# A change to a kernel

A Trainium2 kernel in raw Bass. Each change is traced through the code before it is run; then its result is given, and at the end why.

## The inputs

From the reference program:

~~~python
D_MODEL = 1024
BATCH = 1
SEQ = 1024
DEPTH = 1
N_META = 16
CHUNK = 128
HGRN_HEADS = 4
HGRN_HEAD_DIM = 128
HGRN_WIDTH = HGRN_HEADS * HGRN_HEAD_DIM
CONV_GROUPS = 4
CONV_WIDTH_CH = 512
CONV_K = 3
MIX_WIDTH = HGRN_WIDTH + CONV_WIDTH_CH
IN_PROJ_WIDTH = 4 * HGRN_WIDTH + 3 * CONV_WIDTH_CH
N_EXPERTS = 64
TOP_K = 8
EXPERT_FF = 256
SHARED_FF = 256
ROUTED_SCALE = 2.5
EXPERT_BLOCK = 128
EPS = 1e-6
kernel_name = 'hymba_hgrn2_shortconv_moe'
_drawn_inputs = setup_inputs
def setup_inputs(seed: int = 0) -> dict:
    key = jax.random.key(seed)
    ks = jax.random.split(key, 20)
    nrm = jax.random.normal
    return {
        'x': nrm(ks[0], (BATCH, SEQ, D_MODEL), jnp.float32),
        'meta_tokens': nrm(ks[1], (N_META, D_MODEL), jnp.float32),
        'norm_mix_g': 1.0 + 0.02 * nrm(ks[2], (DEPTH, D_MODEL), jnp.float32),
        'w_in': nrm(ks[3], (DEPTH, D_MODEL, IN_PROJ_WIDTH), jnp.float32) * D_MODEL ** -0.5,
        'lb_table': 0.5 * nrm(ks[4], (DEPTH + 1, HGRN_WIDTH), jnp.float32),
        'hgrn_norm_g': 1.0 + 0.02 * nrm(ks[5], (DEPTH, HGRN_WIDTH), jnp.float32),
        'conv_w': nrm(ks[6], (DEPTH, CONV_K, CONV_WIDTH_CH), jnp.float32) * CONV_K ** -0.5,
        'conv_norm_g': 1.0 + 0.02 * nrm(ks[7], (DEPTH, CONV_WIDTH_CH), jnp.float32),
        'w_out': nrm(ks[8], (DEPTH, MIX_WIDTH, D_MODEL), jnp.float32) * MIX_WIDTH ** -0.5,
        'norm_ffn_g': 1.0 + 0.02 * nrm(ks[9], (DEPTH, D_MODEL), jnp.float32),
        'w_router': nrm(ks[10], (DEPTH, D_MODEL, N_EXPERTS), jnp.float32) * D_MODEL ** -0.5,
        'router_bias': 0.01 * nrm(ks[11], (DEPTH, N_EXPERTS), jnp.float32),
        'w_gate_e': nrm(ks[12], (DEPTH, N_EXPERTS, D_MODEL, EXPERT_FF), jnp.float32) * D_MODEL ** -0.5,
        'w_up_e': nrm(ks[13], (DEPTH, N_EXPERTS, D_MODEL, EXPERT_FF), jnp.float32) * D_MODEL ** -0.5,
        'w_down_e': nrm(ks[14], (DEPTH, N_EXPERTS, EXPERT_FF, D_MODEL), jnp.float32) * EXPERT_FF ** -0.5,
        'w_gate_s': nrm(ks[15], (DEPTH, D_MODEL, SHARED_FF), jnp.float32) * D_MODEL ** -0.5,
        'w_up_s': nrm(ks[16], (DEPTH, D_MODEL, SHARED_FF), jnp.float32) * D_MODEL ** -0.5,
        'w_down_s': nrm(ks[17], (DEPTH, SHARED_FF, D_MODEL), jnp.float32) * SHARED_FF ** -0.5,
        'norm_final_g': 1.0 + 0.02 * nrm(ks[18], (D_MODEL,), jnp.float32),
    }
def setup_inputs(seed=0):
    import zlib
    import numpy as np
    out = dict(_drawn_inputs(seed))
    spreads = {}
    factors = {}
    for name, (base, spread) in spreads.items():
        noise = np.random.default_rng([zlib.crc32(name.encode()), seed]).standard_normal(out[name].shape)
        drawn = base * np.exp(spread * noise) if base else spread * noise
        out[name] = __import__('jax').numpy.asarray(drawn.astype(out[name].dtype))
    for name, factor in factors.items():
        out[name] = (out[name] * factor).astype(out[name].dtype)
    return out
~~~

## The kernel

This version passes the check below. Parts that the changes do not touch are left out, as marked.

~~~python
import itertools
import concourse.bass as bass
from concourse import mybir
from contextlib import ExitStack
F32 = mybir.dt.float32
F32R = mybir.dt.float32r
I32 = mybir.dt.int32
ALU = mybir.AluOpType
ACT = mybir.ActivationFunctionType
P = 128
D = 1024
KT = D // P
T = 1024
TT = T // P
META = 16
ALL = META + T
HEADS = 4
HW = HEADS * P
E_N = 64
TOPK = 8
FF = 256
EPS = 1e-6
LEVELS = [64, 32, 16, 8, 4, 2, 1]
CAP = 160
CAP1 = CAP - P
# ... lines 26 to 32 stand in the diff
ROUTED_SCALE = 2.5
COL_Q, COL_F, COL_I, COL_GB, COL_CV = 0, HW, 2 * HW, 3 * HW, 5 * HW
# ... lines 35 to 37 left out
        self.engine, self.sem, self.base, self.k = engine, sem, 0, 0
# ... lines 39 to 44 left out
        self.steps, self.base, self.k = steps, i * steps + self.start, 0
    def leave(self, turns):
        assert self.k == self.steps, (self.k, self.steps)
        self.base, self.k = self.start + turns * self.steps, 0
def bcast(ap, n):
    return ap.rearrange("p (a o) -> p a o", o=1).to_broadcast([ap.shape[0], ap.shape[1], n])
def shared(nc, tensors):
    with ExitStack() as ctx:
        return [ctx.enter_context(nc.sbuf_tensor(name, shape, F32R)) for name, shape in tensors]
def setup(nc, ctx, ins, K):
    def sb(name, shape, dt=F32):
# ... lines 56 to 76 stand in the diff
    w_in = ins["w_in"].rearrange("l (p t) n -> p (l t) n", t=KT)
    x = ins["x"].rearrange("b (j p) n -> p (b j) n", p=P)
    def keep(name, shape, dt=F32):
        return ctx_out.enter_context(nc.sbuf_tensor(name, shape, dt))
    (WI0,) = shared(nc, (("wi_high", [P, KT, HW]),))
    K.G = keep("G", [P, HEADS, T])
    (WI1,) = shared(nc, (("wi_low", [P, KT, HW]),))
    K.QO = keep("QO", [P, HEADS, T])
    K.V = K.place[:, 0:HEADS * ALL].rearrange("p (c t) -> p c t", t=ALL)
    K.ng = keep("ng", [P, 2, HEADS])
    with ExitStack() as ctx:
        def sb(name, shape, dt=F32):
            return ctx.enter_context(nc.sbuf_tensor(name, shape, dt))
        def ps(name, shape):
            return ctx.enter_context(nc.psum_tensor(name, shape, F32))
        sem = lambda n: ctx.enter_context(nc.semaphore(n))
# ... lines 93 to 113 left out
        WS = [[chunk(m[:, k, :]) for k in two] for two, m in (((2, 3), K.WF), ((0, 1), K.WQ))]
        WC = [[chunk(m[:, k, :]) for k in range(2)] for m in (K.WF, WLO)]
# ... lines 116 to 122 stand in the diff
        names = ("Z", "EZ", "SG", "KK", "BB", "QS", "QE", "DK", "KE", "KTS", "VC", "ST", "SCT")
        used = (HEADS + 1) * ALL + T
        placed = (6 * KT * FF - used) // HW
# ... lines 126 to 130 left out
        rest = K.place[:, used + placed * HW:]
# ... lines 132 to 134 left out
        Z, EZ, SG, KK, BB, QS, QE, DK, KE, KTS, VC, ST, SCT = (tile(k, n) for k, n in enumerate(names))
# ... lines 136 to 140 left out
        bank = [ps(f"bank{i}", [P, 512]) for i in range(2)]
# ... lines 142 to 149 left out
        s_xs, s_tr = sem("x_scaled"), sem("x_transposed")
# ... lines 151 to 163 left out
        blank, fill = xs[0], xs[1][:, 0:2 * CAP].rearrange("p (c w) -> p c w", w=2)
# ... lines 165 to 180 left out
        AHEAD = (2 * KT, 3 * KT // 2)
# ... lines 182 to 191 left out
        def _(sp):
# ... lines 193 to 199 left out
            for k in range(2):
                sp.dma_start(K.wi[:, 4 * k:4 * k + 4, :], w_in[:, 4 * k:4 * k + 4, COL_I:COL_I + HW]).then_inc(s_wi[k], 16)
# ... lines 202 to 227 left out
        def _(pool):
# ... lines 229 to 253 left out
            for l, half in enumerate(LEVELS):
                n = 64 // half
                m = masks[:, l, :].rearrange("p (h b r) -> p h b r", h=HEADS, r=half)
                pool.affine_select(out=m, in_=m, compare_op=ALU.is_ge, fill=0.0, base=0,
                                   pattern=[[0, HEADS], [-2 * half, n], [0, half]], channel_multiplier=1).then_inc(s_cst0, 1)
                pool.wait_ge(s_cst0, 3 + l)
                pool.affine_select(out=m, in_=m, compare_op=ALU.is_ge, fill=0.0, base=half - 1,
                                   pattern=[[0, HEADS], [2 * half, n], [0, half]], channel_multiplier=-1).then_inc(s_cst, 1)
# ... lines 262 to 310 left out
        def _(pe):
# ... lines 312 to 315 left out
            def turned(c):
                n = rows_of(c)
                pe.wait_ge(s_xs, c + 1)
                if c >= 2:
                    pe.wait_ge(s_ev, c - 1)
                rows = xs[c % 2][0:n, :].rearrange("p (k t) -> p t k", t=KT)
                for t in range(KT):
                    last = pe.transpose(pt[2 * (c % 2) + t // 4][:, t % 4, 0:n], rows[:, t, :], K.ident[0:n, 0:n])
                last.then_inc(s_tr, 1)
            def values(j):
# ... lines 326 to 328 left out
                for t in range(KT):
                    if j == 0 and t % 2 == 0:
                        pe.wait_ge(s_wsl, t // 2 + 1)
                    if j == TT:
                        out, rows = bank[j % 2][0:META, :], [m[:, t, 0:META] for m in (K.XH, K.XL)]
                    else:
                        out, rows = bank[j % 2][:, :], [m[:, t, META + j * P:META + j * P + P] for m in (K.XH, K.XL)]
# ... lines 336 to 381 left out
            def turn(hh, r, ahead):
                i = hh * 2 + r
                NS = len(LEVELS) + 1
                def level(l):
# ... lines 386 to 391 left out
                    else:
# ... lines 393 to 395 left out
                        W = WW[l % 2]
                        for h in range(HEADS):
                            late = W[:, h, :].rearrange("p (b z r) -> p b z r", z=2, r=half)[:, :, 1, :]
# ... lines 399 to 643 left out
        def _(dve):
            step = Chain(dve, s_d)
            tt, ts, stt = nc.vector.tensor_tensor, nc.vector.tensor_scalar, nc.vector.scalar_tensor_tensor
# ... lines 647 to 718 left out
            def gate(n):
# ... lines 720 to 760 left out
            def turn(i, ahead):
# ... lines 762 to 775 left out
                def keep_scores(l):
# ... lines 777 to 779 left out
                    _, late = halves(SCT[:, :, :], half)
# ... lines 781 to 830 left out
def phase_out_route(nc, ins, K, xn2_d, acc_d, tbl_d):
# ... lines 832 to 834 left out
    with ExitStack() as ctx:
        def sb(name, shape, dt=F32):
            return ctx.enter_context(nc.sbuf_tensor(name, shape, dt))
        def ps(name, shape):
            return ctx.enter_context(nc.psum_tensor(name, shape, F32))
        sem = lambda n: ctx.enter_context(nc.semaphore(n))
        wo = sb("wo", [P, KT, D])
        wds = K.SW[:, 4 * D:6 * D].rearrange("p (f n) -> p f n", f=2)
        gffn = K.SW[:, 6 * D:7 * D]
        H = [K.SW[:, 7 * D:8 * D], sb("H1", [P, D])[:, :]] + K.slot
        NH = len(H)
# ... lines 846 to 848 left out
        X2 = [work[:, (2 + i) * D:(3 + i) * D] for i in range(2)]
# ... lines 850 to 852 left out
        tail = K.place[:, 2 * HEADS * ALL + 3 * D:]
        wr = tail[:, 0:KT * E_N].rearrange("p (t n) -> p t n", t=KT)
        bias = tail[:, KT * E_N:(KT + 1) * E_N]
        sh = sb("sh", [P, 2 * TT])
        SC, BI, RE, MK, MS, GT, SL = (sb(n, [P, E_N]) for n in ("SC", "BI", "RE", "MK", "MS", "GT", "SL"))
        T1, trash = (K.SW[:, 8 * D + k * E_N:8 * D + (k + 1) * E_N] for k in range(2))
        e0 = sb("e0", [P, E_N])
        m8, s8 = sb("m8", [P, TOPK]), sb("s8", [P, TOPK])
# ... lines 861 to 880 stand in the diff
        gub = ps("gub", [P, 4, P])
        sm = ps("sm", [P, 4 * E_N])
        s_w, s_ws = sem("router_in"), sem("shared_in")
        s_wo, s_c = [sem(f"wo_in{i}") for i in range(2)], sem("gffn_in")
        s_h = [sem(f"h_in{i}") for i in range(NH)]
        s_k0, s_k = sem("patterns_cleared"), sem("patterns_set")
        s_sig, s_ag, s_ix = sem("sigmoids"), sem("slots_written"), sem("indices_ready")
        s_sq, s_ms, s_rt = sem("squares"), sem("mean_squares"), sem("roots")
        s_y, s_op, s_h2 = sem("mixed"), sem("out_projected"), sem("residual_added")
        s_s2, s_r2, s_x2 = sem("squares_summed2"), sem("root2"), sem("xn2_ready")
        s_t2, s_e2 = sem("xn2_turned"), sem("xn2_kept")
        s_xw = [sem(f"xn2_written{i}") for i in range(2)]
        s_lg, s_sc, s_mk, s_ga, s_rk, s_sl = (sem(n) for n in ("logits", "scores_r", "chosen", "gates_r", "ranks", "ranks_read"))
        s_pay, s_sca, s_ti = sem("payload"), sem("table_scattered"), sem("table_in")
        s_gu, s_sg, s_hs, s_yd, s_a = (sem(n) for n in ("shared_gate_up", "sig_shared", "hidden_shared", "shared_out", "acc_tile"))
        s_ao = K.s_ao
        s_all, s_ct, s_row, s_er = sem("all_chosen"), sem("counted"), sem("item_rows"), sem("experts_row")
        s_tx, s_tp, s_pre = sem("rest_repeated"), sem("table_turned"), sem("first_weights_in")
        s_d = sem("dve_steps2")
        block = ctx.enter_context(nc.Block())
# ... lines 901 to 907 stand in the diff
        K.rows_kept = 16 * (TT - len(SLOT_TILES))
        def gu_of(j):
            return ms[0] if j == TT - 2 else gub
# ... lines 911 to 913 left out
        def _(sp):
            for k in range(2):
                sp.dma_start(wo[:, :, 512 * k:512 * k + 512], w_out[:, :, 512 * k:512 * k + 512]).then_inc(s_wo[k], 16)
            sp.dma_start(H[0], x[:, 0, :]).then_inc(s_h[0], 16)
            sp.dma_start(gffn[:, :], ins["norm_ffn_g"].to_broadcast([P, D])).then_inc(s_c, 16)
            sp.dma_start(wr, ins["w_router"].rearrange("l (p t) n -> p (l t) n", t=KT)).then_inc(s_w, 16)
            sp.dma_start(bias, ins["router_bias"].to_broadcast([P, E_N])).then_inc(s_w, 16)
            for j in range(1, NH):
                sp.dma_start(H[j], x[:, j, :]).then_inc(s_h[j], 16)
# ... lines 923 to 925 left out
            def write_acc(j):
                sp.wait_ge(s_a, j + 1)
                sp.dma_start(accv[:, j, :], H[j % NH]).then_inc(s_ag if j in SLOT_TILES else s_ao, 16)
            for j in range(TT):
                if j >= 5:
                    write_acc(j - 5)
                    if j - 5 + NH < TT:
                        sp.wait_ge(s_ao, 16 * (j - 4))
                        sp.dma_start(H[j - 5], x[:, j - 5 + NH, :]).then_inc(s_h[j - 5], 16)
                sp.wait_ge(s_x2, j + 1)
                sp.dma_start(xn2v[:, j, :], X2[j % 2]).then_inc(s_xw[j % 2], 16)
# ... lines 937 to 945 left out
            sp.wait_ge(s_pre, 16 * 5)
# ... lines 947 to 953 stand in the diff
            pool.iota(pidx[:, :], [[0, 1]], base=-E_N, channel_multiplier=1, allow_small_or_imprecise_dtypes=True).then_inc(s_k, 1)
# ... lines 955 to 968 stand in the diff
                    pool.indirect_dma_start(tbl_d, bass.IndirectOffsetOnAxis(ap=si[:, j * TOPK + k:j * TOPK + k + 1], axis=0),
# ... lines 970 to 972 left out
            pool.indirect_dma_start(tbl.rearrange("i c w -> i (c w)"), None, tbl_rows,
# ... lines 974 to 983 stand in the diff
            done = {"turn": 0, "down": 0}
# ... lines 985 to 992 left out
            def project(j, half, part):
# ... lines 994 to 999 left out
                rows = slice(j * P, j * P + P)
# ... lines 1001 to 1006 left out
            def turn(j):
                pe.wait_ge(s_x2, j + 1)
                if j:
# ... lines 1010 to 1016 stand in the diff
                done["turn"] += 1
# ... lines 1018 to 1026 left out
            def ranks(j):
                if j == 0:
                    pe.wait_ge(s_k, N_SET)
# ... lines 1030 to 1033 left out
                last.then_inc(s_rk, 1)
            def hidden_free(j):
                if j == 0:
                    pe.wait_ge(s_ws, 48)
                else:
                    pe.wait_ge(s_hs, j if gu_of(j) is gub and gu_of(j - 1) is gub else j - 1)
# ... lines 1040 to 1043 left out
            def hidden_part(j, part):
# ... lines 1045 to 1048 left out
                if part == 3:
                    last.then_inc(s_gu, 1)
# ... lines 1051 to 1092 left out
            pe.matmul(sm[:, 2 * E_N:3 * E_N], K.ones[:, :], MS[:, :], start=True, stop=True).then_inc(s_ct, 1)
# ... lines 1094 to 1096 left out
            pe.matmul(op[0][0:1, 0:ITEMS], exf[0:ITEMS, :], K.ident[0:ITEMS, 0:ITEMS], start=True, stop=True).then_inc(s_er, 1)
            hidden_free(TT - 1)
# ... lines 1099 to 1112 stand in the diff
            down(TT - 1)
        @block.scalar
        def _(act):
# ... lines 1116 to 1126 left out
            def keep(j):
                act.wait_ge(s_t2, j + 1)
                for k in range(2):
                    last = act.copy(K.xT[:, 4 * k:4 * k + 4, j * P:j * P + P], td[k][:, :, :])
                last.then_inc(s_e2, 1)
            def row_squares(j):
# ... lines 1133 to 1135 left out
                act.activation(junk, H[j % NH], ACT.Square, accum_out=sh[:, j:j + 1]).then_inc(s_s2, 1)
                act.wait_ge(s_s2, j + 1)
                act.activation(sh[:, TT + j:TT + j + 1], sh[:, j:j + 1], ACT.Sqrt, bias=K.eps[:, 0:1], scale=1.0 / D).then_inc(s_r2, 1)
            def score(j):
# ... lines 1140 to 1142 left out
                act.activation(SC[:, :], sm[:, 0:E_N], ACT.Sigmoid).then_inc(s_sc, 1)
            def shared_sigmoid(j):
                act.wait_ge(s_gu, j + 1)
                if j:
                    act.wait_ge(s_hs, j)
                act.activation(sgs[:, :, :], gu_of(j)[:, 0:2, :], ACT.Sigmoid).then_inc(s_sg, 1)
# ... lines 1149 to 1176 left out
        def _(dve):
            step = Chain(dve, s_d)
            tt, ts, stt = nc.vector.tensor_tensor, nc.vector.tensor_scalar, nc.vector.scalar_tensor_tensor
            def mix(j):
# ... lines 1181 to 1193 left out
                tt(K.QO[:, :, cols], K.QO[:, :, cols], G[:, :, cols], ALU.mult).then_inc(s_y, 1)
            def residual(j):
                dve.wait_ge(s_h[j % NH], 16 * (j // NH + 1))
                for half in range(2):
                    dve.wait_ge(s_op, 2 * j + half + 1)
                    cols = slice(512 * half, 512 * half + 512)
                    tt(H[j % NH][:, cols], H[j % NH][:, cols], op[half][:, :], ALU.add).then_inc(s_h2, 1)
            def normed(j):
                if j == 0:
                    dve.wait_ge(s_c, 16)
                dve.wait_ge(s_r2, j + 1)
                step(nc.vector.reciprocal(sh[:, TT + j:TT + j + 1], sh[:, TT + j:TT + j + 1]))
# ... lines 1206 to 1214 stand in the diff
                    dve.wait_ge(s_k, N_SET)
                    step(nc.vector.memset(lowi[E_N:, :], 0.0))
                    step(ts(rowc[E_N:, :], pidx[E_N:, :], 1.0, None, ALU.add))
# ... lines 1218 to 1227 left out
            def place(j):
                dve.wait_ge(s_rk, j + 1)
# ... lines 1230 to 1244 left out
            def shared_hidden(j):
# ... lines 1246 to 1250 left out
                tt(hs_of(j)[:, :, :], sgs[:, :, :], gu[:, 2:4, :], ALU.mult).then_inc(s_hs, 1)
            def accumulate(j):
                for half in range(2):
                    dve.wait_ge(s_yd, 2 * j + half + 1)
                    cols = slice(512 * half, 512 * half + 512)
                    last = tt(H[j % NH][:, cols], H[j % NH][:, cols], td[half][:, :, :].rearrange("p a n -> p (a n)"), ALU.add)
                last.then_inc(s_a, 1)
# ... lines 1258 to 1265 stand in the diff
                if j >= LAG + 1:
                    shared_hidden(j - LAG - 1)
# ... lines 1268 to 1291 left out
            step(ts(rowi[:, :], rw[0:ITEMS, :], float(TABLE_ROWS - 1), None, ALU.min))
            step(ts(exf, tex, float(E_N - 1), lowi[:, 0:1], ALU.min, ALU.add))
            dve.sem_inc(s_row, 1)
# ... lines 1295 to 1303 stand in the diff
            accumulate(TT - 3)
# ... lines 1305 to 1323 stand in the diff
def expert_weights(ins):
    return (ins["w_gate_e"].rearrange("l e (p t) f -> p (l e) t f", t=KT),
            ins["w_up_e"].rearrange("l e (p t) f -> p (l e) t f", t=KT),
            ins["w_down_e"].rearrange("l e (f p) n -> p (l e) f n", p=P))
def phase_experts(nc, ins, K, xn2_d, acc_d, out):
    weights = expert_weights(ins)
    WR = K.WR
    with ExitStack() as ctx:
        def sb(name, shape, dt=F32):
            return ctx.enter_context(nc.sbuf_tensor(name, shape, dt))
        def ps(name, shape):
            return ctx.enter_context(nc.psum_tensor(name, shape, F32))
        sem = lambda n: ctx.enter_context(nc.semaphore(n))
# ... lines 1337 to 1343 stand in the diff
        HH = [sb(f"hidh{i}", [P, 2, P], F32R) for i in two]
# ... lines 1345 to 1368 stand in the diff
        A = [sb(f"A{j}", [P, D]) for j in range(TT)]
        junk = [sb(f"junkf{i}", [P, D]) for i in two]
        ss, rt = sb("ssf", [P, TT]), sb("rtf", [P, TT])
        gf = sb("gf", [P, D])
        s_a = [sem(f"acc_in{j}") for j in range(4)]
# ... lines 1374 to 1382 stand in the diff
        def _(sp):
            def load(n, q, matrices):
                e = sp.value_load(K.expert[0:1, bass.ds(n, 1)], min_val=0, max_val=E_N - 1)
                for k in matrices:
# ... lines 1387 to 1389 left out
                        sp.sem_inc(turn["sp"], 1)
                        sp.wait_ge(s_yr, n - 1)
                        sp.sem_inc(turn["sp"], 1)
                    elif k == 0:
                        sp.wait_ge(s_gu, n * 2 - 2)
                        sp.sem_inc(turn["sp"], 1)
# ... lines 1396 to 1403 left out
            sp.dma_start(gf[:, :], ins["norm_final_g"].rearrange("(o n) -> o n", o=1).to_broadcast([P, D])).then_inc(s_gf, 16)
# ... lines 1405 to 1411 left out
            sp.sem_inc(turn["sp"], 1)
# ... lines 1413 to 1418 left out
                sp.dma_start(outv[:, j, :], A[j][:, :]).then_inc(s_out, 16)
            sp.wait_ge(s_out, 16 * TT)
# ... lines 1421 to 1444 stand in the diff
                pool.wait_ge(s_si, n * 2 + 2)
                pool.sem_inc(turn["pool"], 1)
                pool.wait_ge(s_yk, n + 2)
                pool.sem_inc(turn["pool"], 1)
                pool.indirect_dma_start(acc_q, bass.IndirectOffsetOnAxis(ap=si[q][1][:, :], axis=0), YF[q][:, :], None,
                                        compute_op=ALU.add,
                                        bounds_check=QUARTERS * T - 1, oob_is_err=False).then_inc(s_ad, 16)
# ... lines 1452 to 1456 left out
            def turn_(i, q, ahead):
                n = i * 2 + q
# ... lines 1459 to 1488 stand in the diff
                turn_(0, q, 2)
            with pool.Fori(1, last) as i:
                for q in two:
                    turn_(i, q, 2)
            for q in two:
# ... lines 1494 to 1518 stand in the diff
                for k in two:
                    if f == 0:
# ... lines 1521 to 1528 stand in the diff
                pe.wait_ge(s_yk, n + 1)
                pe.wait_ge(s_dlo, n + 1)
# ... lines 1531 to 1537 left out
            def down(q, n, g):
# ... lines 1539 to 1541 left out
                for f in two:
                    hh, hl = HH[q][:, f, :], HL[q][:, f, :]
                    pe.matmul(yp[g][:, :], hh, high[:, f, cols], start=(f == 0), stop=False)
                    pe.matmul(yp[g][:, :], hh, low[:, f, cols], start=False, stop=False)
                    last = pe.matmul(yp[g][:, :], hl, high[:, f, cols], start=False, stop=(f == 1))
                last.then_inc(s_y, 1)
# ... lines 1548 to 1576 stand in the diff
                for q in two:
                    turn_(i, q, 2)
            turn_(last, 0, 2)
# ... lines 1580 to 1582 left out
        def _(act):
            act.sem_inc(s_ya, 2)
            act.sem_inc(s_yk, 1)
            def high_down(q, n, loads):
# ... lines 1587 to 1599 stand in the diff
            def evict_rest(q, n):
# ... lines 1601 to 1604 left out
            def evict(q, n, g):
                act.wait_ge(s_y, n * 2 + (g + 4))
                act.activation(YE[q][:, 512 * g:512 * g + 512], yp[g][:, :], ACT.Copy, scale=gt[q][0][:, 0:1]).then_inc(s_ya, 1)
            def turn_(i, q, ahead):
                n = i * 2 + q
                if ahead >= 1:
                    high_down(q, n, i + 1)
# ... lines 1612 to 1635 stand in the diff
                for q in two:
                    turn_(i, q, 2)
            turn_(last, 0, 2)
# ... lines 1639 to 1641 left out
            for j in range(TT):
# ... lines 1643 to 1649 left out
                act.activation(rt[:, j:j + 1], ss[:, j:j + 1], ACT.Sqrt, bias=K.eps[:, 0:1], scale=1.0 / D).then_inc(s_r, 1)
        @block.vector
# ... lines 1652 to 1657 stand in the diff
            def hidden(f, q, n):
                dve.wait_ge(s_ss, n * 2 + f + 1)
                step(tt(SS[:, f, :], SS[:, f, :], gu[f][:, 0, :], ALU.mult))
                if f == 0:
                    dve.wait_ge(s_y, n * 2 + 1)
                step(tt(HF[q][:, f, :], SS[:, f, :], gu[f][:, 1, :], ALU.mult))
                dve.sem_inc(s_gk, 1)
                step(nc.vector.tensor_copy(HH[q][:, f, :], HF[q][:, f, 0:P]))
# ... lines 1666 to 1675 stand in the diff
            with dve.Fori(0, last) as i:
# ... lines 1677 to 1684 left out
            for j in range(TT):
# ... lines 1686 to 1688 left out
                nc.vector.scalar_tensor_tensor(A[j][:, :], A[j][:, :], rt[:, j:j + 1], gf[:, :], ALU.mult, ALU.mult).then_inc(s_o, 1)
def build(nc, ins, out):
    xn2_d = nc.dram_tensor("xn2_rows", (T + CAP, D), F32, kind="Internal").ap()
# ... lines 1692 to 1696 left out
    K = Kept()
    with ExitStack() as ctx:
        setup(nc, ctx, ins, K)
        with ExitStack() as wide:
            (K.XH,) = shared(nc, (("xT_high", [P, KT, ALL]),))
            K.xT = wide.enter_context(nc.sbuf_tensor("xT", [P, KT, ALL], F32))[:, :, 0:T]
            with ExitStack() as mix:
                (K.XL,) = shared(nc, (("xT_low", [P, KT, ALL]),))
                K.SW = mix.enter_context(nc.sbuf_tensor("SW", [P, KT * ALL], F32))
# ... lines 1706 to 1724 left out
~~~

## The check

Each version is built for the chip and then run in the instruction-level simulator with its race detector on. The run must end, and the outputs must be finite and agree with the reference within bounds. A version can fail by a data race, a semaphore race, a deadlock, NaN or inf, wrong values, a read of memory that it has not written, or a refusal by the build. The simulator fills memory that was never written with NaN and refuses most reads of bytes that still belong to an earlier tile. The race detector takes semaphore waits and drains, with what follows from them, as order. Queue order serves between TensorE's matmuls and transposes, except in the row-tile case below; on another engine it does not order a compute instruction's write after an earlier compute instruction's read, whatever the distance. It also counts as data races, when nothing orders them, two engines on one PSUM bank and 32-partition quadrant, reads included; two matmuls from different row tiles of one tiling mode into one bank and quadrant; and two Pool instructions in which different Q7 cores both read or both write the same 16 partitions, the cores being counted from each operand's start partition. A wait on an engine's compute instruction covers its earlier compute instructions. Most reads of SBUF or PSUM bytes last written under another tensor's name are refused, padding included.

## Change 1, to the kernel above

~~~diff
--- before.py
+++ after.py
@@ -26,7 +26,7 @@
 QUARTERS = P // CAP1
 DQ = D // QUARTERS
 ITEMS = E_N + (T * TOPK) // CAP + 3
-PAIRS = ITEMS // 2
+RUNS = CAP // CAP1
 MORE = -(-T // CAP) - 1
 CHUNKS = MORE + 1
 TABLE_ROWS = E_N * CHUNKS + 1
@@ -56,21 +56,21 @@
         return ctx.enter_context(nc.sbuf_tensor(name, shape, dt))
     K.ident = sb("ident", [P, P])
     K.ones = sb("ones", [P, P])
-    K.tab = sb("tables", [P, 4 * ITEMS + PAIRS])
-    K.idx = [K.tab[:, k * ITEMS:(k + 1) * ITEMS].bitcast(I32) for k in range(2)]
-    K.gate = [K.tab[:, (2 + k) * ITEMS:(3 + k) * ITEMS] for k in range(2)]
-    K.rest = K.tab[:, 4 * ITEMS:4 * ITEMS + PAIRS].bitcast(I32)
+    K.tab = sb("tables", [P, max((3 + RUNS) * ITEMS, 2 * HW)])
+    K.idx = K.tab[:, 0:ITEMS].bitcast(I32)
+    K.gate = [K.tab[:, (1 + k) * ITEMS:(2 + k) * ITEMS] for k in range(2)]
+    K.quart = K.tab[:, 3 * ITEMS:(3 + RUNS) * ITEMS].bitcast(I32)
     K.expert = sb("expert", [1, ITEMS], I32)
     K.pairs = sb("pairs", [1, 1], I32)
     K.eps = sb("eps", [P, 1])
     (K.WF,) = shared(nc, (("wf_parts", [P, 4, D]),))
     K.wi = sb("wi", [P, KT, HW])
     slots = K.wi[:, :, :].rearrange("p t n -> p (t n)")
+    K.XQ = [slots[:, i * RUNS * DQ:(i + 1) * RUNS * DQ] for i in range(2)]
     K.slot = [slots[:, i * D:i * D + D] for i in range(4)]
     (K.WQ,) = shared(nc, (("wq_parts", [P, 6, D]),))
     K.place = sb("place", [P, 2 * 3 * KT * FF])
     K.s_g = [ctx.enter_context(nc.semaphore(f"gathered{i}")) for i in range(2)]
-    K.s_gr = ctx.enter_context(nc.semaphore("rest_gathered"))
     K.s_ao = ctx.enter_context(nc.semaphore("acc_written"))
     K.WR = [[K.place[:, (3 * i + k) * KT * FF:(3 * i + k + 1) * KT * FF] for k in range(3)] for i in range(2)]
 def phase_front(nc, ctx_out, ins, K, parts_d, xn2_d, acc_d, tbl_d):
@@ -116,7 +116,7 @@
         raws = [K.place[:, (2 + i) * D:(3 + i) * D] for i in range(2)]
         duo = [K.WQ[:, 4:6, :], XP[:, :, :]]
         masks = sb("masks", [P, len(LEVELS), HEADS * 64], mybir.dt.int16)
-        restart = sb("restart", [P, HEADS, P])
+        restart = K.tab[:, HW:2 * HW].rearrange("p (h t) -> p h t", h=HEADS)
         cw = sb("cw", [P, 3, HEADS])
         C = K.place[:, HEADS * ALL:(HEADS + 1) * ALL]
         B = K.place[:, (HEADS + 1) * ALL:(HEADS + 1) * ALL + T]
@@ -861,20 +861,18 @@
         gs = sb("gs", [P, 1])
         si = sb("si", [P, TT * TOPK], I32)
         pay = sb("pay", [P, TT, TOPK, 2])
-        before = sb("before", [P, P])
-        sgs, hs = sb("sgs", [P, 2, P]), sb("hs", [P, 2, P])
-        pairsel = sb("pairsel", [ITEMS, PAIRS])
-        par = sb("par", [ITEMS, 2])
-        quarter, side, lowi, rowc, pidx = (sb(n, [P, 1]) for n in ("quarter", "side", "lowi", "rowc", "pidx"))
+        before = K.place[:, 5 * KT * FF:5 * KT * FF + P]
+        sgs, hs = sb("sgs", [P, 2, P]), tail[:, KT * E_N + 128:KT * E_N + 128 + 2 * P].rearrange("p (f t) -> p f t", f=2)
+        quarter, lowi, rowc, pidx = (sb(n, [P, 1]) for n in ("quarter", "lowi", "rowc", "pidx"))
         rowi = sb("rowi", [ITEMS, 1], I32)
         twos = tail[0:1, (KT + 1) * E_N:(KT + 1) * E_N + 32]
         late = wo[:, 0:2, :].rearrange("p c n -> p (c n)")
         tbl = late[0:ITEMS, 0:2 * CAP].rearrange("i (c w) -> i c w", w=2)
-        tbx = late[0:ITEMS, 320:320 + 2 * P].rearrange("i (k a c) -> i k a c", k=2, c=CAP1)
-        tbq = late[0:ITEMS, 640:640 + 4 * CAP1].rearrange("i (h q c) -> i h q c", h=2, q=2)
-        cnt, ext, inc, le, zero = (late[:, 768 + k * E_N:768 + (k + 1) * E_N] for k in range(5))
-        tex, base, rw, exf = (late[:, 1152 + 16 * k:1152 + 16 * k + 1] for k in range(4))
-        pr, tj = late[0:1, 1216:1217], late[0:1, 1232:1264]
+        tbx = late[0:ITEMS, 320:320 + RUNS * P].rearrange("i (s a c) -> i s a c", s=RUNS, c=CAP1)
+        tgx = late[0:ITEMS, 320 + RUNS * P:320 + (RUNS + 1) * P].rearrange("i (a c) -> i a c", c=CAP1)
+        cnt, ext, inc, le, zero = (late[:, 1152 + k * E_N:1152 + (k + 1) * E_N] for k in range(5))
+        tex, base, rw, exf = (late[:, 1536 + 16 * k:1536 + 16 * k + 1] for k in range(4))
+        pr, tj = late[0:1, 1600:1601], late[0:1, 1616:1648]
         ms = [ps(f"ms{i}", [P, HEADS, P]) for i in range(2)]
         op = [ps(f"op{k}", [P, 512]) for k in range(2)]
         td = [ps(f"td{i}", [P, 4, P]) for i in range(2)]
@@ -901,7 +899,7 @@
         xn2v = xn2_d[0:T, :].rearrange("(j p) n -> p j n", p=P)
         accv = acc_d[0:T, :].rearrange("(j p) n -> p j n", p=P)
         tbl_rows = tbl_d.rearrange("(i c) w -> i (c w)", c=CAP)
-        N_SET = 6
+        N_SET = 5
         LAG = 3
         SLOT_TILES = (2, 3, 4)
         SOON = (2, 3)
@@ -947,7 +945,6 @@
         @block.gpsimd
         def _(pool):
             pool.memset(before[:, :], 1.0).then_inc(s_k0, 1)
-            pool.memset(pairsel[:, :], 1.0).then_inc(s_k0, 1)
             pool.iota(lowi[:, :], [[0, 1]], base=0, channel_multiplier=1, allow_small_or_imprecise_dtypes=True).then_inc(s_k0, 1)
             pool.iota(rowc[:, :], [[0, 1]], base=0, channel_multiplier=CHUNKS, allow_small_or_imprecise_dtypes=True).then_inc(s_k0, 1)
             pool.iota(e0[:, :], [[CHUNKS * CAP, E_N]], base=1, channel_multiplier=0, allow_small_or_imprecise_dtypes=True).then_inc(s_k, 1)
@@ -955,14 +952,9 @@
             pool.iota(twos, [[2, 32]], base=1, channel_multiplier=0, allow_small_or_imprecise_dtypes=True).then_inc(s_k, 1)
             pool.iota(pay[:, :, :, 0], [[P, TT], [0, TOPK]], base=0, channel_multiplier=1,
                       allow_small_or_imprecise_dtypes=True).then_inc(s_k, 1)
-            pool.wait_ge(s_k0, 4)
+            pool.wait_ge(s_k0, 3)
             pool.affine_select(out=before[:, :], in_=before[:, :], compare_op=ALU.is_gt, fill=0.0,
                                base=0, pattern=[[1, P]], channel_multiplier=-1).then_inc(s_k, 1)
-            pool.affine_select(out=pairsel[:, :], in_=pairsel[:, :], compare_op=ALU.is_ge, fill=0.0,
-                               base=0, pattern=[[-2, PAIRS]], channel_multiplier=1).then_inc(s_k0, 1)
-            pool.wait_ge(s_k0, 5)
-            pool.affine_select(out=pairsel[:, :], in_=pairsel[:, :], compare_op=ALU.is_ge, fill=0.0,
-                               base=1, pattern=[[2, PAIRS]], channel_multiplier=-1).then_inc(s_k, 1)
             for j in range(TT):
                 for k in range(TOPK):
                     pool.wait_ge(s_pay, j * TOPK + k + 1)
@@ -974,10 +966,10 @@
                                     bass.IndirectOffsetOnAxis(ap=rowi[:, :], axis=0)).then_inc(s_ti, 16)
             pool.wait_ge(s_ag, 16 * len(SLOT_TILES))
             pool.wait_ge(s_ix, 1)
-            pool.indirect_dma_start(K.slot[0], None, xn2_d, bass.IndirectOffsetOnAxis(ap=K.idx[0][:, 0:1], axis=0)) \
-                .then_inc(K.s_g[0], 16)
-            pool.indirect_dma_start(K.slot[2][:, 0:D // 2], None, xn2_d.rearrange("r (h n) -> (r h) n", h=2), bass.IndirectOffsetOnAxis(ap=K.rest[:, 0:1], axis=0)) \
-                .then_inc(K.s_gr, 16)
+            quarters_d = xn2_d.rearrange("r (b n) -> (r b) n", b=QUARTERS)
+            for s in range(RUNS):
+                pool.indirect_dma_start(K.XQ[0][:, s * DQ:(s + 1) * DQ], None, quarters_d,
+                                        bass.IndirectOffsetOnAxis(ap=K.quart[:, s:s + 1], axis=0)).then_inc(K.s_g[0], 16)
             pool.wait_ge(s_ti, 16)
         @block.tensor
         def _(pe):
@@ -1010,7 +1002,7 @@
                     pe.wait_ge(s_e2, j)
                 if done["down"]:
                     pe.wait_ge(s_a, done["down"])
-                rows = X2[j % 2].rearrange("p (t k) -> p t k", t=KT)
+                rows = X2[j % 2].rearrange("p (k t) -> p t k", t=KT)
                 for t in range(KT):
                     last = pe.transpose(td[t // 4][:, t % 4, :], rows[:, t, :], K.ident[:, :])
                 last.then_inc(s_t2, 1)
@@ -1099,14 +1091,16 @@
             hidden_part(TT - 1, 0)
             hidden_part(TT - 1, 1)
             pe.wait_ge(s_ti, 16)
+            pe.wait_ge(s_tx, 1)
+            for s in range(RUNS):
+                out = ms[1][:, s, 0:ITEMS] if s < RUNS - 1 else op[1][:, 3 * ITEMS:4 * ITEMS]
+                last = pe.transpose(out, tbx[:, s, :, :].rearrange("i a c -> i (a c)"), K.ident[0:ITEMS, 0:ITEMS])
+            last.then_inc(s_tp, 1)
             for k in range(2):
                 pe.transpose(op[1][:, k * ITEMS:(k + 1) * ITEMS], tbl[:, 0:P, k], K.ident[0:ITEMS, 0:ITEMS])
-            pe.wait_ge(s_tx, 4)
-            for k in range(2):
-                pe.transpose(op[1][:, 2 * P + k * ITEMS:2 * P + (k + 1) * ITEMS], tbx[:, k, :, :].rearrange("i a c -> i (a c)"),
-                             K.ident[0:ITEMS, 0:ITEMS])
-            pe.matmul(ms[1][:, 0, 0:PAIRS], tbq[:, :, :, :].rearrange("i h q c -> i (h q c)"), pairsel[:, :],
-                      start=True, stop=True).then_inc(s_tp, 1)
+            pe.wait_ge(s_tx, 2)
+            pe.transpose(op[1][:, 2 * ITEMS:3 * ITEMS], tgx[:, :, :].rearrange("i a c -> i (a c)"),
+                         K.ident[0:ITEMS, 0:ITEMS]).then_inc(s_tp, 1)
             hidden_part(TT - 1, 2)
             hidden_part(TT - 1, 3)
             down(TT - 2)
@@ -1206,9 +1200,7 @@
                 if j >= 2:
                     dve.wait_ge(s_t2, j - 1)
                     dve.wait_ge(s_xw[j % 2], 16 * (j // 2))
-                by_k = [a.rearrange("p (k t) -> p k t", t=KT) for a in (H[j % NH], gffn[:, :])]
-                stt(X2[j % 2].rearrange("p (t k) -> p k t", t=KT), by_k[0], sh[:, TT + j:TT + j + 1], by_k[1], ALU.mult, ALU.mult) \
-                    .then_inc(s_x2, 1)
+                stt(X2[j % 2], H[j % NH], sh[:, TT + j:TT + j + 1], gffn[:, :], ALU.mult, ALU.mult).then_inc(s_x2, 1)
             def choose(j):
                 if j == 0:
                     dve.wait_ge(s_w, 32)
@@ -1258,8 +1250,6 @@
             mix(0)
             for j in range(QUARTERS):
                 step(nc.vector.memset(quarter[j * CAP1:(j + 1) * CAP1, :], float(j)))
-            for h in range(2):
-                step(nc.vector.memset(side[h * 2 * CAP1:(h + 1) * 2 * CAP1, :], float(h)))
             for j in range(TT):
                 if j + 1 < TT:
                     mix(j + 1)
@@ -1295,9 +1285,6 @@
             step(ts(tj, twos, inc[0:1, E_N - 1:E_N], None, ALU.is_lt))
             step(nc.vector.reduce_sum(pr, tj, mybir.AxisListType.X))
             step(ts(K.pairs[:, :], pr, float(E_N // 2 - 1), None, ALU.add))
-            for q in range(2):
-                step(nc.vector.reduce_sum(par[:, q:q + 1], K.ident[0:ITEMS, :].rearrange("p (m q) -> p q m", q=2)[:, q, :],
-                                          mybir.AxisListType.X))
             shared_hidden(TT - 3)
             accumulate(TT - 4)
             shared_hidden(TT - 2)
@@ -1305,19 +1292,19 @@
             dve.wait_ge(s_er, 1)
             step(nc.vector.tensor_copy(K.expert[:, :], op[0][0:1, 0:ITEMS]))
             dve.wait_ge(s_ti, 16)
+            nc.vector.tensor_copy(tbx[:, :, :, :], tbl[:, :, 0].rearrange("i (s o c) -> i s o c", s=RUNS, o=1)
+                                  .to_broadcast([ITEMS, RUNS, QUARTERS, CAP1])).then_inc(s_tx, 1)
+            nc.vector.tensor_copy(tgx[:, :, :], tbl[:, P:CAP, 1].rearrange("i (o c) -> i o c", o=1)
+                                  .to_broadcast([ITEMS, QUARTERS, CAP1])).then_inc(s_tx, 1)
+            dve.wait_ge(s_tp, 1)
+            by_run = K.quart.rearrange("p (n s) -> p s n", s=RUNS)
+            ts(by_run[:, 0:RUNS - 1, :], ms[1][:, :, 0:ITEMS], float(QUARTERS), quarter[:, 0:1], ALU.mult, ALU.add)
+            step(ts(by_run[:, RUNS - 1, :], op[1][:, 3 * ITEMS:4 * ITEMS], float(QUARTERS), quarter[:, 0:1], ALU.mult, ALU.add))
+            dve.sem_inc(s_ix, 1)
+            dve.wait_ge(s_tp, 2)
+            nc.vector.tensor_copy(K.idx, op[1][:, 0:ITEMS])
             for k in range(2):
-                nc.vector.tensor_copy(tbx[:, k, :, :], tbl[:, P:CAP, k].rearrange("i (o c) -> i o c", o=1)
-                                      .to_broadcast([ITEMS, QUARTERS, CAP1])).then_inc(s_tx, 1)
-            for q in range(2):
-                ts(tbq[:, :, q, :], tbl[:, P:CAP, 0].rearrange("i (o c) -> i o c", o=1).to_broadcast([ITEMS, 2, CAP1]),
-                   par[:, q:q + 1], None, ALU.mult).then_inc(s_tx, 1)
-            dve.wait_ge(s_tp, 1)
-            nc.vector.tensor_copy(K.idx[0], op[1][:, 0:ITEMS])
-            nc.vector.tensor_copy(K.gate[0], op[1][:, ITEMS:2 * ITEMS])
-            ts(K.rest, ms[1][:, 0, 0:PAIRS], 2.0, side[:, 0:1], ALU.mult, ALU.add)
-            ts(K.idx[1], op[1][:, 2 * P:2 * P + ITEMS], float(QUARTERS), quarter[:, 0:1], ALU.mult, ALU.add)
-            step(nc.vector.tensor_copy(K.gate[1], op[1][:, 2 * P + ITEMS:2 * P + 2 * ITEMS]))
-            dve.sem_inc(s_ix, 1)
+                nc.vector.tensor_copy(K.gate[k], op[1][:, (1 + k) * ITEMS:(2 + k) * ITEMS])
             shared_hidden(TT - 1)
             accumulate(TT - 2)
             accumulate(TT - 1)
@@ -1337,7 +1324,7 @@
         two = range(2)
         WH = [sb(f"WH{i}", [P, KT * FF], F32R) for i in two]
         WL = [sb(f"WL{i}", [P, KT * FF], F32R) for i in two]
-        XG, XR = K.slot[0:2], K.slot[2][:, 0:D // 2]
+        XQ = K.XQ
         XS = sb("XS", [P, 2, KT, CAP])
         SS = sb("SS", [P, 2, CAP])
         HF = [sb(f"HF{i}", [P, 2, CAP]) for i in two]
@@ -1345,24 +1332,20 @@
         HL = [sb(f"hidr{i}", [P, 2, P], F32R) for i in two]
         YE = [sb(f"YE{i}", [P, D]) for i in two]
         YF = [sb(f"YF{i}", [P, DQ]) for i in two]
-        gi = [sb(f"gi{i}", [P, 1], I32) for i in two]
-        gj = sb("gj", [P, 1], I32)
+        gi = [sb(f"gi{i}", [P, RUNS], I32) for i in two]
         si = [(sb(f"sia{i}", [P, 1], I32), sb(f"sib{i}", [P, 1], I32)) for i in two]
         gt = [(sb(f"gta{i}", [P, 1]), sb(f"gtb{i}", [P, 1])) for i in two]
-        halves_d = xn2_d.rearrange("r (h n) -> (r h) n", h=2)
+        quarters_d = xn2_d.rearrange("r (b n) -> (r b) n", b=QUARTERS)
         acc_q = acc_d.rearrange("r (j n) -> (r j) n", j=QUARTERS)
         gu = [ps(f"gu{f}", [P, 2, CAP]) for f in two]
-        xp = [ps(f"xp{i}", [P, 4, P]) for i in two]
         yp = [ps(f"ype{h}", [P, 512]) for h in two]
         yr = ps("yrest", [P, DQ])
-        yp0 = yp[0][:, :].rearrange("p (t s) -> p t s", t=4)
         s_raw = [[sem(f"weights_in{i}{k}") for k in range(3)] for i in two]
         s_dhi, s_dlo = sem("down_high"), sem("down_low")
-        s_gi, s_gj, s_si = sem("gather_index"), sem("rest_index"), sem("scatter_index")
-        s_g, s_gr = K.s_g, K.s_gr
+        s_gi, s_si = sem("gather_index"), sem("scatter_index")
+        s_g = K.s_g
         s_gt, s_ad, s_free = sem("gates_set"), sem("rows_added"), sem("rows_free")
-        s_tm, s_xk = sem("x_turned"), sem("x_kept")
-        s_tr, s_rk = sem("rest_turned"), sem("rest_kept")
+        s_xk = sem("x_turned")
         s_gu, s_gk = sem("gate_up_done"), sem("gate_up_used")
         s_ss, s_he, s_hc = sem("sig_e"), sem("hidden_e"), sem("hidden_steps")
         s_y, s_ya, s_yr, s_yk = sem("y_done"), sem("y_kept"), sem("rest_done"), sem("rest_stored")
@@ -1374,9 +1357,10 @@
         s_gf, s_s, s_r, s_rc, s_o, s_out = sem("gfinal_in"), sem("squares_f"), sem("roots_f"), sem("recips_f"), sem("rows_f"), sem("out_written")
         accv = acc_d[0:T, :].rearrange("(j p) n -> p j n", p=P)
         outv = out.rearrange("b (j p) n -> p (b j) n", p=P)
-        turn = {e: sem(f"turn_{e}") for e in ("sp", "pool")}
+        turn = {e: sem(f"turn_{e}") for e in ("sp", "pool", "dve")}
         block = ctx.enter_context(nc.Block())
         LIMIT = ITEMS // 2 - 1
+        LANDED = 16 * RUNS
         def pairs(engine):
             return engine.value_load(K.pairs[0:1, 0:1], min_val=E_N // 2 - 1, max_val=LIMIT - 1)
         @block.sync
@@ -1421,24 +1405,21 @@
         @block.gpsimd
         def _(pool):
             def gather(q, n):
-                pool.tensor_copy(gi[q][:, :], K.idx[0][:, bass.ds(n, 1)]).then_inc(s_gi, 1)
+                pool.tensor_copy(gi[q][:, :], K.quart[:, bass.ds(n * RUNS, RUNS)]).then_inc(s_gi, 1)
                 pool.wait_ge(s_gi, n - 1)
                 pool.sem_inc(turn["pool"], 1)
-                pool.indirect_dma_start(XG[q][:, :], None, xn2_d, bass.IndirectOffsetOnAxis(ap=gi[q][:, :], axis=0)) \
-                    .then_inc(s_g[q], 16)
-            def gather_rest(m):
-                pool.tensor_copy(gj[:, :], K.rest[:, bass.ds(m, 1)]).then_inc(s_gj, 1)
-                pool.wait_ge(s_gj, m)
-                pool.sem_inc(turn["pool"], 1)
-                pool.indirect_dma_start(XR, None, halves_d, bass.IndirectOffsetOnAxis(ap=gj[:, :], axis=0)) \
-                    .then_inc(s_gr, 16)
+                gather_runs(q, [gi[q][:, s:s + 1] for s in range(RUNS)])
+            def gather_runs(q, index):
+                for s in range(RUNS):
+                    pool.indirect_dma_start(XQ[q][:, s * DQ:(s + 1) * DQ], None, quarters_d,
+                                            bass.IndirectOffsetOnAxis(ap=index[s], axis=0)).then_inc(s_g[q], 16)
             def gates(n, q):
                 for r in two:
                     last = pool.tensor_copy(gt[q][r][:, :], K.gate[r][:, bass.ds(n, 1)])
                 last.then_inc(s_gt, 1)
             def add_rows(n, q):
-                for r in two:
-                    pool.tensor_copy(si[q][r][:, :], K.idx[r][:, bass.ds(n, 1)]).then_inc(s_si, 1)
+                pool.tensor_copy(si[q][0][:, :], K.idx[:, bass.ds(n, 1)]).then_inc(s_si, 1)
+                pool.tensor_copy(si[q][1][:, :], K.quart[:, bass.ds(n * RUNS + (RUNS - 1), 1)]).then_inc(s_si, 1)
                 if not isinstance(n, int) or n > 0:
                     pool.wait_ge(s_ad, n * 32)
                     pool.sem_inc(s_free, 1)
@@ -1459,30 +1440,19 @@
                 if ahead >= 1:
                     gates(n + 1, 1 - q)
                 if ahead >= 2:
-                    pool.wait_ge(s_g[q], i * 16 + 32)
+                    pool.wait_ge(s_g[q], i * LANDED + 2 * LANDED)
                     pool.sem_inc(turn["pool"], 1)
-                    pool.wait_ge(s_tm, n * 2 + 6)
+                    pool.wait_ge(s_xk, n + 3)
                     pool.sem_inc(turn["pool"], 1)
                     gather(q, n + 4)
-                    if q == 0:
-                        pool.wait_ge(s_gr, i * 16 + 32)
-                        pool.sem_inc(turn["pool"], 1)
-                        pool.wait_ge(s_tr, i + 2)
-                        pool.sem_inc(turn["pool"], 1)
-                        gather_rest(i + 2)
                 add_rows(n, q)
             pool.sem_inc(s_free, 2)
-            pool.indirect_dma_start(XG[1][:, :], None, xn2_d, bass.IndirectOffsetOnAxis(ap=K.idx[0][:, 1:2], axis=0)).then_inc(s_g[1], 16)
+            gather_runs(1, [K.quart[:, RUNS + s:RUNS + s + 1] for s in range(RUNS)])
             gates(0, 0)
-            pool.wait_ge(s_g[0], 16)
-            pool.wait_ge(s_tm, 2)
-            gather(0, 2)
-            pool.wait_ge(s_gr, 16)
-            pool.wait_ge(s_tr, 1)
-            gather_rest(1)
-            pool.wait_ge(s_g[1], 16)
-            pool.wait_ge(s_tm, 4)
-            gather(1, 3)
+            for q in two:
+                pool.wait_ge(s_g[q], LANDED)
+                pool.wait_ge(s_xk, q + 1)
+                gather(q, 2 + q)
             pool.wait_ge(K.s_ao, K.rows_kept)
             last = pairs(pool)
             for q in two:
@@ -1494,25 +1464,13 @@
                 turn_(last, q, 1)
             turn_(last + 1, 0, 0)
             for q in two:
-                pool.wait_ge(s_g[q], last * 16 + 32)
+                pool.wait_ge(s_g[q], last * LANDED + 2 * LANDED)
                 pool.sem_inc(turn["pool"], 1)
-            pool.wait_ge(s_gr, last * 16 + 32)
-            pool.sem_inc(turn["pool"], 1)
             pool.wait_ge(s_ad, last * 64 + 96)
             pool.sem_inc(turn["pool"], 1)
         @block.tensor
         def _(pe):
             pe.sem_inc(s_y, 3)
-            def turned(q):
-                rows = XG[q][:, :].rearrange("p (t k) -> p t k", t=KT)
-                for t in range(KT):
-                    last = pe.transpose(xp[t // 4][:, t % 4, :], rows[:, t, :], K.ident[:, :])
-                    if t % 4 == 3:
-                        last.then_inc(s_tm, 1)
-            def rest_turned(bank):
-                for t in range(KT // 2):
-                    last = pe.transpose(bank[:, t, :], XR[:, t * P:t * P + P], K.ident[:, :])
-                last.then_inc(s_tr, 1)
             def gate_up(q, n, f, loads):
                 if n is not None:
                     pe.wait_ge(s_gk, n * 2 + (f - 1))
@@ -1521,8 +1479,6 @@
                         pe.wait_ge(s_raw[q][k], loads * 16)
                     raw = WR[q][k][:, :].rearrange("p (t f) -> p t f", t=KT)
                     for t in range(KT):
-                        if n is None and f == 0 and k == 0 and t % 4 == 0:
-                            pe.wait_ge(s_xk, t // 4 + 1)
                         last = pe.matmul(gu[f][:, k, :], raw[:, t, f * P:f * P + P], XS[:, q, t, :], start=(t == 0), stop=(t == KT - 1))
                 last.then_inc(s_gu, 1)
             def down_rest(q, n):
@@ -1548,29 +1504,14 @@
             def turn_(i, q, ahead):
                 n = i * 2 + q
                 if ahead >= 1:
-                    pe.wait_ge(s_xk, n * 2 + 4)
-                    pe.wait_ge(s_rk, i * 2 + (2 * q + 2))
+                    pe.wait_ge(s_xk, n + 2)
                     gate_up(1 - q, n + 1, 0, i + (q + 1))
-                if ahead >= 2:
-                    pe.wait_ge(s_g[q], i * 16 + 32)
-                    turned(q)
-                if ahead >= 1:
                     gate_up(1 - q, n + 1, 1, None)
-                if ahead >= 2 and q == 0:
-                    pe.wait_ge(s_gr, i * 16 + 32)
-                    pe.wait_ge(s_xk, n * 2 + 6)
-                    rest_turned(xp[0])
                 down_rest(q, n)
                 for g in two:
                     down(q, n, g)
-            pe.wait_ge(s_gr, 16)
-            rest_turned(yp0)
-            pe.wait_ge(s_g[0], 16)
-            turned(0)
-            pe.wait_ge(s_rk, 2)
+            pe.wait_ge(s_xk, 1)
             gate_up(0, None, 0, 1)
-            pe.wait_ge(s_g[1], 16)
-            turned(1)
             gate_up(0, None, 1, None)
             last = pairs(pe)
             with pe.Fori(0, last) as i:
@@ -1587,13 +1528,6 @@
                 act.wait_ge(s_y, n * 2 + 1)
                 act.wait_ge(s_raw[q][2], loads * 16)
                 act.activation(WH[q][:, :], WR[q][2][:, :], ACT.Copy).then_inc(s_dhi, 1)
-            def keep(h, q, n):
-                act.wait_ge(s_tm, n * 2 + (h + 1))
-                act.copy(XS[:, q, 4 * h:4 * h + 4, 0:P], xp[h][:, :, :]).then_inc(s_xk, 1)
-            def keep_rest(h, m, bank):
-                act.wait_ge(s_tr, m + 1)
-                act.copy(XS[:, :, 4 * h:4 * h + 4, P:CAP],
-                         bank[:, :, 2 * CAP1 * h:2 * CAP1 * (h + 1)].rearrange("p t (q s) -> p q t s", q=2)).then_inc(s_rk, 1)
             def sigmoid(f, n):
                 act.wait_ge(s_gu, n * 2 + (f + 1))
                 act.activation(SS[:, f, :], gu[f][:, 0, :], ACT.Sigmoid).then_inc(s_ss, 1)
@@ -1612,24 +1546,12 @@
                     sigmoid(0, n + 1)
                 if ahead == 1:
                     high_down(1 - q, n + 1, i + 2)
-                if ahead >= 2:
-                    keep(0, q, n + 2)
-                    keep(1, q, n + 2)
                 if ahead >= 1:
                     sigmoid(1, n + 1)
-                if ahead >= 2 and q == 0:
-                    keep_rest(0, i + 1, xp[0])
-                    keep_rest(1, i + 1, xp[0])
                 evict_rest(q, n)
                 for g in two:
                     evict(q, n, g)
-            keep_rest(0, 0, yp0)
-            keep_rest(1, 0, yp0)
-            keep(0, 0, 0)
-            keep(1, 0, 0)
             sigmoid(0, 0)
-            keep(0, 1, 1)
-            keep(1, 1, 1)
             sigmoid(1, 0)
             last = pairs(act)
             with act.Fori(0, last) as i:
@@ -1652,6 +1574,13 @@
         def _(dve):
             step = Chain(dve, s_hc)
             tt = nc.vector.tensor_tensor
+            def turned(q, n, landed):
+                if n is not None:
+                    dve.wait_ge(s_gu, n * 2 - 2)
+                dve.wait_ge(s_g[q], landed)
+                dve.sem_inc(turn["dve"], 1)
+                nc.vector.transpose(XS[:, q, :, :].rearrange("p t (s j) -> p s t j", s=RUNS),
+                                    XQ[q].rearrange("p (s i t) -> p s t i", s=RUNS, t=KT)).then_inc(s_xk, 1)
             def low_down(q, n):
                 dve.wait_ge(s_dhi, n + 1)
                 tt(WL[q][:, :], WR[q][2][:, :], WH[q][:, :].bitcast(F32), ALU.subtract).then_inc(s_dlo, 1)
@@ -1666,10 +1595,14 @@
                 tt(HL[q][:, f, :], HF[q][:, f, 0:P], HH[q][:, f, :].bitcast(F32), ALU.subtract).then_inc(s_he, 1)
             def turn_(i, q, ahead):
                 n, o = i * 2 + q, 1 - q
+                if ahead >= 2:
+                    turned(q, n + 2, i * LANDED + 2 * LANDED)
                 low_down(q, n)
                 if ahead >= 1:
                     hidden(0, o, n + 1)
                     hidden(1, o, n + 1)
+            for q in two:
+                turned(q, None, LANDED)
             hidden(0, 0, 0)
             hidden(1, 0, 0)
             last = pairs(dve)
~~~

### Trace

1. Hunks in order.
- `PAIRS` becomes `RUNS` = 160 // 32 = 5; QUARTERS = 4, DQ = 256, ITEMS = 64 + 51 + 3 = 118.
- `K.tab` widens to max(944, 1024) = 1024 columns: `K.idx` 0..117, `K.gate` 118..353, `K.quart` 354..943. `K.XQ` are two 1280-column views of `wi`; `s_gr` goes.
- `restart` moves to `K.tab` 512..1023.
- `before` and `hs` move into `K.place`; `pairsel`, `par`, `side` go; `late` gets new offsets and `tgx`.
- `N_SET` 6 to 5; Pool drops `pairsel`, waits `s_k0` 3.
- First gather: five quarter gathers on `K.s_g[0]`.
- `turn`: stride `(k t)`.
- PE table transposes into `ms[1]` and `op[1]`, `s_tp` twice.
- `normed` writes X2 in natural order; `side` and `par` writers go.
- DVE table copies reordered, new `s_tp` waits.
- Experts phase: `xp`, `s_tm`, `s_tr`, `s_rk` go; Pool gathers runs; PE and ACT turning is replaced by DVE `turned`, incrementing `s_xk`.

2. Offsets. `late` has 2048 columns: `tbl` 0..319, `tbx` 320..959, `tgx` 960..1087, `cnt`..`zero` 1152..1471, `tj` ends at 1647. All disjoint. `tail` starts at 2·4·1040 + 3072 = 11392 and has 896 columns: `wr` 0..511, `bias` 512..575, `twos` 576..607, `hs` 640..895, an exact fit. `before` is 10240..10367, inside 8320..11391; the lines that assign that range (850 to 852) and load the first weights are left out.

3. `restart` under the name "tables". It is written in the front phase, and `K.quart` overwrites columns 354..943 a phase later, under the same name. Every column read later (0..943) is written by the DVE copies first. No foreign bytes are read.

4. `N_SET`. Increments of `s_k` left: `e0`, `pidx`, `twos`, `pay`, the `before` select, 5 in all. `s_k0`: memset and two iotas, 3. Both waits ask for the full count and can be met.

5. First gather. `K.XQ[0]` is `wi` 0..1279, covering slot 0 and part of slot 1. `H` = two buffers plus `K.slot`, NH = 6, so tiles 2, 3, 4 are slots 0, 1, 2. `pool.wait_ge(s_ag, 16 * len(SLOT_TILES))` waits for all three stores at the full 48. `XQ[1]` (1280..2559) is first filled in the next block. `s_ix` follows `step(ts(by_run[:, RUNS - 1, :], ...))`, which covers the earlier `ts`, so `K.quart` is complete.

6. Shapes. `ms[1]` is [P, 4, 128]; runs 0..3 take 118 columns each, run 4 takes `op[1]` 354..471, below 512. `by_run[:, 0:4, :]` is [P, 4, 118], matching `ms[1][:, :, 0:ITEMS]`. Partition p = 32a + c holds 4·token + a, the quarter row.

7. Bank use of `op[1]` by two engines. PE issues five transposes, `last.then_inc(s_tp, 1)` on the one into 354..471, then with no wait two transposes into `op[1][:, k * ITEMS:(k + 1) * ITEMS]` (0..235), then after `pe.wait_ge(s_tx, 2)` one into 236..353, raising `s_tp` to 2. All those into `op[1]` write 128 partitions of one 2 KiB bank, since `op` is [P, 512] fp32.
DVE does `dve.wait_ge(s_tp, 1)`, reads `ms[1]`, then reads `op[1][:, 3 * ITEMS:4 * ITEMS]` on all 128 partitions. `dve.wait_ge(s_tp, 2)` stands only after that read.
Is the read ordered with the three later PE writes? Value 1 of `s_tp` covers only the first five transposes. In the other direction, PE waits only on `s_tx` 2, raised by the `tgx` copy, which precedes the read in the DVE stream; PE does not wait on `s_ix` or `s_d` between these lines. The Trainium skill, "PSUM — Partial Sum Buffer", states that a TensorE write and a VectorE read in one bank and quadrant collide even at disjoint columns, so the guard must go by bank. The passing version raised `s_tp` once, on the final matmul, after all `op[1]` writes; the split removes that guard. Neither side waits for the other, on any schedule: a bank conflict that the detector counts as a data race.

8. `pe.wait_ge(s_tx, 1)`. Both increments come from one engine, and the Trainium skill, "PSUM — Partial Sum Buffer", gives the VectorE queue as strict FIFO; value 1 belongs to the `tbx` copy. After `s_tp` 2 the reads of 0..353 are ordered. The later PE reuse of `op[1]` and `ms[1]`, if any, is in lines left out.

9. DVE transpose. Input view per partition: s steps 256, t steps 1, i steps 8; output: s steps 32, t steps 160, j steps 1; three free dimensions each. The Trainium skill, "VectorE: DVE Perf Modes", says the transpose works in 32×32 blocks, SBUF to SBUF. Input partition 32a + c, element i holds feature 256a + 8i + t of token c; the output puts it on partition 32a + i, so feature = 8p + t, matching the weights' `(p t)` layout. `turn` with `(k t)` on natural X2 gives the same feature 8k + t. Values agree. Whether strided fp32 operands are accepted, the Trainium skill does not say; a refusal is possible but not shown.

10. Counts in the experts phase. `s_g[q]` gains 80 per item. DVE prologue waits 80 for each q, `s_xk` reaches 2. Pool waits `s_xk` q + 1 before refilling `XQ[q]`. Trip i = 0, q = 0: `turned(0, 2, 160)` waits `s_gu` 2 (item 0 done with `XS[:, 0]`), `s_xk` becomes 3; Pool waits n + 3 = 3 and gathers item 4; PE waits n + 2 = 2 for item 1. Trip i = 10, q = 1, n = 21: `s_gu` 44 is item 21 complete, landed 960 is the twelfth fill of q = 1 (item 23), `s_xk` 24 = n + 3. Each fill starts only after the previous full multiple of 80 was awaited, so no wait is met by mixed fills. In the last trips `ahead` 1 gathers nothing, and `last * LANDED + 2 * LANDED` keeps the old pattern scaled by 5; the DVE tail is in lines left out.

11. Cycle check. `turned` for item n + 2 needs `s_gu` 2n + 2, from PE's previous turn, which needs `s_xk` n + 1 and `s_gk` from DVE's earlier turns. No cycle appears. The removed PE wait on `s_xk` inside `gate_up` is replaced by `pe.wait_ge(s_xk, 1)`.

12. Space. `tab` grows by 493 columns, while `restart` (512), `before`, `hs` and `pairsel` are freed; PSUM loses `xp`. No growth overall.

13. Weighing. The conflict of step 7 is certain on every schedule and lies in the routing phase, before the experts phase. A build refusal of the strided transpose would come earlier but is only possible; the placement of `before` rests on unseen lines. The forecast is a data race on the bank of `op[1]`, between the DVE read of columns 354..471 and the PE transposes into 0..353.

Verdict before the run: it fails with a data race (chance of passing: 6 in 100).

### Result

The version failed with a data race.

~~~text
PsumBankConflict: PSUM bank conflict (core 0): DVE READ(op1) and the earlier PE WRITE(op1) both use PSUM bank 3, partitions 0-31, and nothing orders them: the earlier instruction is PE instruction #2681 and engine DVE is only synchronized with PE instructions through #2678.
Prior Instruction I-4529 :  PE Matmult wait:S[rest_repeated]>=2 out=[dt.float32@op1_set+236:[[512, 128], [1, 118]]] in=[dt.float32@ident_set:[[128, 118], [1, 118]], dt.float32@wo_set+960:[[8192, 118], [1, 128]]] start_tensor_calc=True stop_tensor_calc=True is_transpose=True tile_size=(128, 128) tile_position=(0, 0)  update:S[table_turned]++1
Current Instruction I-5510 : DVE TensorScalarPtr out=[dt.int32@tables_set+358:[[1024, 128], [5, 118]]] in=[dt.float32@op1_set+354:[[512, 128], [1, 118]], 4, dt.float32@quarter_set:[[1, 128], [1, 1]]] op0=AluOpType.mult reverse0=False op1=AluOpType.add reverse1=False apply_transpose=False is_tensor_scalar_addr=False is_scalar_tensor_tensor=False is_tensor_tensor_scan=False negate_second_output=False  update:S[dve_steps2]++1
~~~

## Trying a fix

Step 7 found this fault: the DVE read at `op1_set+354` is run 4's, and PE's write at `op1_set+236` is the `tgx` transpose that raises `table_turned` to 2. Run 4 needs a bank idle after `s_tp` 1; `op[0]` supplies one and keeps `s_ix` early.

~~~diff
--- before.py
+++ after.py
@@ -1094,5 +1094,5 @@
             pe.wait_ge(s_tx, 1)
             for s in range(RUNS):
-                out = ms[1][:, s, 0:ITEMS] if s < RUNS - 1 else op[1][:, 3 * ITEMS:4 * ITEMS]
+                out = ms[1][:, s, 0:ITEMS] if s < RUNS - 1 else op[0][:, 3 * ITEMS:4 * ITEMS]
                 last = pe.transpose(out, tbx[:, s, :, :].rearrange("i a c -> i (a c)"), K.ident[0:ITEMS, 0:ITEMS])
             last.then_inc(s_tp, 1)
@@ -1300,5 +1300,5 @@
             by_run = K.quart.rearrange("p (n s) -> p s n", s=RUNS)
             ts(by_run[:, 0:RUNS - 1, :], ms[1][:, :, 0:ITEMS], float(QUARTERS), quarter[:, 0:1], ALU.mult, ALU.add)
-            step(ts(by_run[:, RUNS - 1, :], op[1][:, 3 * ITEMS:4 * ITEMS], float(QUARTERS), quarter[:, 0:1], ALU.mult, ALU.add))
+            step(ts(by_run[:, RUNS - 1, :], op[0][:, 3 * ITEMS:4 * ITEMS], float(QUARTERS), quarter[:, 0:1], ALU.mult, ALU.add))
             dve.sem_inc(s_ix, 1)
             dve.wait_ge(s_tp, 2)
~~~

The printed PE code after `s_tp` 1 does not write `op[0]`, and the `K.expert` copy out of it precedes the `tbx` copy whose `s_tx` 1 PE awaits. Both directions are ordered; no count or space changes. The remaining risk is a fault hidden behind this one: the strided DVE transpose in the experts phase, the left-out tail counts, or the placement of `before` and `hs`. A pass is likelier than not. Chance of passing: 77 in 100.

The patched version passed the check.

The pass confirms that the reported pair is gone; the patched version was not run on a chip. The patch cures the fault: run 4 lies in a bank that the three later table transposes do not write, and DVE still raises `s_ix` before it waits for `s_tp` 2, so nothing of the change is given up. The forecast speaks of printed PE code only; that the left-out bodies of `hidden_part` and `down` spare `op[0]` is likely, and the race detector reported no conflict there.

## Why change 1 failed

The message bears out step 7. PE instruction #2678 is the transpose that raises `s_tp` to 1, and #2681, three transposes later, is the one into `op[1]` columns 236..353, which the DVE read does not wait for.

A chip would be harmed whenever the accesses overlap: the page named in step 7 reports `PSUM_COLLISION` and mostly wrong read data, here gather indices (not run).

The trace in hindsight. Step 7 decided it. Step 12 is too quick in its conclusion of no growth: `K.tab` is allocated in `setup` and lives through every phase, while each freed tensor belongs to one phase. `restart` (512 columns) offsets the 493 only in the front phase. `before`, `hs`, `pairsel`, `par` and `side` free 446 in the routing phase, and the experts phase frees only `gj` while `gi` widens. The patched version shows that the space still sufficed.

The patched version keeps the DVE transpose, `before` and `restart` unchanged. That settles, for the build and the simulator only, the refusal doubted in step 9 and the placement of `before` in step 2. Steps 2, 8 and 10 rested partly on left-out lines and said so; step 4 counted five `s_k` increments, all printed. The trace named no second fault.

To carry over. When one semaphore increment is split so that a PSUM reader starts earlier, list every PE write issued after the first increment and check by bank and quadrant, not by column, that none lands in a bank and quadrant read under that first wait, unless the write itself waits for that read.
